# A change to a kernel

A Trainium2 kernel in raw Bass. Each change is traced through the code before it is run; then its result is given, and at the end why.

## The inputs

From the reference program:

~~~python
D_MODEL = 1024
BATCH = 1
SEQ = 256
DEPTH = 1
CHUNK = 64
N_HEADS_A = 4
HEAD_DIM_A = 64
WIDTH_A = N_HEADS_A * 2 * HEAD_DIM_A
Q_BLOCK = 128
N_HEADS_B = 8
HEAD_DIM_B = 64
WIDTH_B = N_HEADS_B * HEAD_DIM_B
N_PREV_CHUNKS = 8
REL_CLIP = 128
IN_COLS = 3 * WIDTH_A + 3 * WIDTH_B + 2 * D_MODEL
N_EXPERTS = 32
TOP_K = 4
D_FF = 1024
SWIGLU_ALPHA = 1.702
SWIGLU_LIMIT = 7.0
EXPERT_BLOCK = 128
DEEPNORM_ALPHA = (2 * DEPTH) ** 0.25
DEEPNORM_BETA = (8 * DEPTH) ** -0.25
LN_EPS = 1e-5
DEPTH_2 = 2
CONV_DIM = D_MODEL // 2
CONV_WIDTH = 3
HG_HEADS = 4
HG_DK = 128
HG_DV = (D_MODEL // 2) // HG_HEADS
HG_FDIM = HG_HEADS * HG_DK
HG_WIDTH = HG_HEADS * HG_DV
SB_HEADS = 16
SB_HEAD_DIM = D_MODEL // SB_HEADS
SB_WIDTH = SB_HEADS * SB_HEAD_DIM
D_FF_2 = 4 * D_MODEL
N_EVEN = (DEPTH_2 + 1) // 2
N_ODD = DEPTH_2 // 2
AB_IN = 3 * CONV_DIM + 2 * HG_FDIM + 2 * HG_WIDTH
AB_MIX = CONV_DIM + HG_WIDTH
EPS = 1e-6
_drawn_inputs = setup_inputs
def setup_inputs(seed=0):
    out = dict(first_inputs(seed))
    for name, value in second_inputs(seed + 1).items():
        if name != "x":
            out[name + "_2"] = value
    return out
def setup_inputs(seed=0):
    import zlib
    import numpy as np
    out = dict(_drawn_inputs(seed))
    spreads = {}
    factors = {'b_gate': 8.0,
     'lambda_q1': 24.707,
     'lambda_k1': 3.845,
     'lambda_q2': 4.682,
     'lambda_k2': 6.963,
     'subln_w': 5.234,
     'rel_bias': 8.0,
     'w_branch_b': 2.9,
     'b_router': 8.0,
     'b_exp_in': 8.0,
     'b_exp_out': 8.0,
     'norm_mix_2': 4.687,
     'norm_mlp_2': 23.16,
     'hg_norm_2': 64.0,
     'lb_logits_2': 7.597,
     'q_norm_2': 200.0,
     'k_norm_2': 200.0,
     'w_qkv_2': 8.0,
     'w_out_c_2': 8.0}
    for name, (base, spread) in spreads.items():
        noise = np.random.default_rng([zlib.crc32(name.encode()), seed]).standard_normal(out[name].shape)
        drawn = base * np.exp(spread * noise) if base else spread * noise
        out[name] = __import__('jax').numpy.asarray(drawn.astype(out[name].dtype))
    for name, factor in factors.items():
        out[name] = (out[name] * factor).astype(out[name].dtype)
    return out
~~~

## The kernel

This version passes the check below. Parts that the changes do not touch are left out, as marked.

~~~python
import math
from contextlib import ExitStack
import concourse.bass as bass
import concourse.mybir as mybir
F32 = mybir.dt.float32
F32R = mybir.dt.float32r
I32 = mybir.dt.int32
ALU = mybir.AluOpType
ACT = mybir.ActivationFunctionType
AX = mybir.AxisListType.X
ds = bass.ds
P = 128
D = 1024
S = 256
TT = S // P
KT = D // P
COLS = 512
CK = 4
RING = 4
AHEAD = 2
LOADED = AHEAD + RING
# ... lines 22 to 38 left out
        self.nc, self.ctx, self.dram = nc, ctx, dram
        self.chunk = 0
        self.chain = 0
        self.parts = 0
    def sb(self, name, shape, dt=F32, ctx=None):
        return (ctx or self.ctx).enter_context(self.nc.sbuf_tensor(name, shape, dt))
    def sem(self, name):
        return self.ctx.enter_context(self.nc.semaphore(name))
# ... lines 47 to 88 left out
        c.xth = c.sb("xth", [P, KT, S], F32R, ctx=early)
        c.xtl = c.sb("xtl", [P, KT, S], F32R, ctx=early)
# ... lines 91 to 97 left out
    c.psum = ctx.enter_context(nc.psum_tensor("banks", [P, 8, COLS], F32))
    c.bank = [c.psum[:, b, :] for b in range(8)]
    c.arrived = [c.sem(f"arrived{s}") for s in range(RING)]
    c.high_ready = c.sem("high_ready")
    c.low_ready = c.sem("low_ready")
# ... lines 103 to 109 left out
    c.silu = c.sb("silu_c", [P, KT, PANELS - 1 + GROUP])
    c.fold = c.sb("fold", [P, GROUP])
    c.summed = c.sem("mod_summed")
    c.folded = c.sem("mod_folded")
    c.mod_rows = nc.dram_tensor("mod_rows", [2 * PANELS, COLS], F32).ap()
# ... lines 115 to 122 left out
def load_chunk(c, sp, n, slot, src, whole=False):
    if not isinstance(n, int) or n >= RING:
        sp.wait_ge(c.used if whole else c.low_ready, n - RING + 1)
    sp.dma_start(c.raw[:, slot], src).then_inc(c.arrived[slot], 16)
# ... lines 127 to 139 left out
    rows = slice(h * CK // 2, (h + 1) * CK // 2)
# ... lines 141 to 147 left out
        for chunk, banks in ((n, first_banks), (n + 1, last_banks)):
# ... lines 149 to 154 left out
def multiply_rows(c, pe, n, slot, k0, banks, first, last, xh=None, xl=None, long=False, turn=None,
                  ks=range(CK)):
# ... lines 157 to 169 left out
def multiply_tile(c, pe, n, slot, k0, bank, m, first, done=None, last=True, turn=None):
    pe.wait_ge(c.low_ready, n + 1)
    toks = slice(m * P, m * P + P)
    for k in range(CK):
        if turn is not None and k % 2 == 0:
            pe.wait_ge(c.xl_ready, turn + FOR_ROWS.index((m, (k0 + k) // 2)) + 1)
        for j, (x, w) in enumerate(((c.xth, c.wh), (c.xth, c.wl), (c.xtl, c.wh))):
            mm = pe.matmul(bank[:, :], x[:, k0 + k, toks], w[:, slot, k], start=first and k == 0 and j == 0,
# ... lines 178 to 180 left out
def multiply_cols(c, pe, n, slot, k0, banks, first, last, xh=None, xl=None, turn=None, ready=(1, 2, 3, 4), half=None):
    xh, xl = xh or c.xth, xl or c.xtl
    pe.wait_ge(half or c.low_ready, 1 if half else n + 1)
    for k in range(CK):
# ... lines 185 to 188 left out
        for b in range(COLS // P):
            out = banks[b // 2][:, (b % 2) * S:(b % 2) * S + S]
            cols = slice(b * P, b * P + P)
            for j, (w, x) in enumerate(((c.wh, xh), (c.wh, xl), (c.wl, xh))):
                mm = pe.matmul(out, w[:, slot, k, cols], x[:, k0 + k, :],
# ... lines 194 to 196 left out
def linked(c, dve, ins):
    c.chain += 1
    ins.then_inc(c.vec_step, 1)
    dve.wait_ge(c.vec_step, c.chain)
# ... lines 201 to 205 left out
def layer_norm_dve(c, dve, v, x, gain, shift):
# ... lines 207 to 215 left out
    for m in range(TT):
        last = dve.scalar_tensor_tensor(x[:, m], x[:, m], c.mv[:, m, 0:1], gain, ALU.subtract, ALU.mult)
    linked(c, dve, last)
    dve.wait_ge(c.rs_ready, v + 1)
    for m in range(TT):
        last = dve.scalar_tensor_tensor(x[:, m], x[:, m], c.rs[:, m:m + 1], shift, ALU.mult, ALU.add)
    linked(c, dve, last)
def turn_pe(c, pe, v, x, banks, kt=KT):
# ... lines 224 to 229 left out
def turn_columns_pe(c, pe, x, at, banks, kt=4):
# ... lines 231 to 236 left out
def turn_act(c, act, v, banks, kt=KT, at=0):
# ... lines 238 to 241 left out
def turn_dve(c, dve, v, banks, kt=KT, at=0):
    for b in range(kt // 2):
        dve.wait_ge(c.xh_ready, v + b + 1)
        part = slice(at + 2 * b, at + 2 * b + 2)
        dve.tensor_tensor(c.xtl[:, part, :], banks[b][:, :].rearrange("p (k s) -> p k s", k=2),
                          c.xth[:, part, :].bitcast(F32), ALU.subtract).then_inc(c.xl_ready, 1)
def turned_all(c, pe, v, kt=KT):
    pe.wait_ge(c.xl_ready, v + kt // 2)
PANEL = 2
PANELS = 6 * D // COLS
GIVEN = 8
GIVEN_IN = (0, 0, 0, 0, 1, 1, 2, 1, 2, 1)
class ModPart:
    def __init__(self, c, layer, first, count, bank, rows, sums, name):
        self.layer, self.first, self.count, self.bank = layer, first, count, bank
        self.chunks = PANEL * count
        self.W = c.chunk
        c.parts += 1
        self.stored = 16 * c.parts
        self.number = c.parts
        self.sums = sums
        self.rows = rows
        self.loaded = c.sem(name + "bias_loaded")
        self.done = c.sem(name + "done")
        self.early = 0
        self.given = 0
    def number_of(self, j):
        return self.W + j - self.early
def ada_source(c, layer, j):
    return rows_cols(c.dram["ada_w_2"][layer], j % 2 * 512, j // 2 * COLS)
GROUP = 32
def mod_chunk(c, pe, part, j):
    if j >= part.chunks:
        return
    n = part.number_of(j)
    pe.wait_ge(c.arrived[n % RING], (n // RING + 1) * 16)
    mod_product(c, pe, part, j, c.raw[:, n % RING]).then_inc(c.used, 1)
def keep_busy(c, pe, bank, count):
    for _ in range(count):
        pe.matmul(bank[:, 0:P], c.ident[:, :], c.ident[:, :], start=True, stop=True, skip_group_check=True)
def mod_product(c, pe, part, j, rows):
    p, h = j // PANEL, j % PANEL
    for k in range(CK):
        mm = pe.matmul(c.bank[part.bank][k * GROUP:k * GROUP + GROUP, :],
# ... lines 286 to 289 left out
def mod_sums_dve(c, dve, part):
    dve.wait_ge(c.used, part.W + part.chunks - part.early)
    dve.tensor_copy(part.sums, c.bank[part.bank]).then_inc(c.summed, 1)
def mod_fold_pe(c, pe, part):
    pe.wait_ge(c.summed, part.number)
    pe.matmul(c.bank[part.bank][0:GROUP, :], c.fold[:, :], part.sums, start=True, stop=True
              ).then_inc(c.folded, 1)
def mod_passed(c, eng, split_ready, part):
    eng.wait_ge(c.used, part.W + part.chunks - part.early)
    eng.sem_inc(split_ready, part.chunks - part.early)
def mod_bias_load(c, act, part):
    lo = part.first * COLS
    act.dma_start(part.rows, c.dram["ada_b_2"][part.layer, lo:lo + part.count * COLS].rearrange(
        "(j n) -> j n", n=COLS)).then_inc(part.loaded, 16)
def mod_bias_dve(c, dve, part):
    dve.wait_ge(c.folded, part.number)
    dve.wait_ge(part.loaded, 16)
    dve.tensor_tensor(part.rows, c.bank[part.bank][0:part.count, :], part.rows, ALU.add).then_inc(part.done, 1)
def mod_turn_pe(c, pe, part, n):
    pe.wait_ge(part.done, 1)
# ... lines 310 to 320 left out
def mod_store_act(c, act, part):
    act.wait_ge(part.done, 1)
    row = part.layer * PANELS + part.first
    act.dma_start(c.mod_rows[row:row + part.count, :], part.rows).then_inc(c.mod_stored, 16)
# ... lines 325 to 329 left out
def phase_in(c):
    nc, d = c.nc, c.dram
    W = c.chunk
    panels = 10
    after = panels * 2
# ... lines 335 to 339 left out
    c.lam = c.sb("lam", [P, 4], ctx=c.mix)
# ... lines 341 to 347 stand in the diff
    x_loaded = [c.sem(f"x_loaded{m}") for m in range(TT)]
# ... lines 349 to 359 left out
    evacuated = c.sem("in_evacuated")
# ... lines 361 to 369 stand in the diff
        return sum(GIVEN_IN[0:p + 1])
    with ExitStack() as local, nc.Block() as block:
        with ExitStack() as early:
            given_rows = [c.sb("given0", [P, CK, COLS], ctx=early)]
            given_rows.append(c.sb("given1", [P, CK, COLS], ctx=early))
# ... lines 375 to 424 left out
        def _(pool):
# ... lines 426 to 430 left out
            def done(ins):
# ... lines 432 to 501 left out
        def _(dve):
# ... lines 503 to 531 left out
            def given_chunk(i):
# ... lines 533 to 540 left out
                for k in range(CK):
                    scale = c.silu[:, h * CK + k, PANELS - 1:PANELS]
# ... lines 543 to 550 left out
            for p in range(panels):
# ... lines 552 to 580 left out
                for b in range(2):
# ... lines 582 to 588 left out
                    else:
                        g = slice((p - 6) * COLS, (p - 5) * COLS)
                        last = dve.tensor_tensor(c.gates[:, b, g], banks[b][:, :], c.gates[:, TT - 1, g], ALU.add)
# ... lines 592 to 623 left out
ATTENDED = 2 * HA + HB
def load_first(c, sp, n):
    layer, e, which = first_chunks()[n]
# ... lines 627 to 631 left out
    units = ATTENDED
# ... lines 633 to 636 left out
    weighed = c.unit_weighed = c.sem("weighed")
    flipped = c.unit_flipped = c.sem("flipped")
    keyed = c.unit_keyed = c.sem("keyed")
    mixed = c.unit_mixed = c.sem("mixed")
    kept = c.unit_kept = c.sem("kept")
# ... lines 642 to 646 left out
    block = c.block
# ... lines 648 to 654 left out
        total = c.sb("total", [P, 2, 2], ctx=local)
# ... lines 656 to 659 left out
        part = c.first_part = ModPart(c, 0, 0, FIRST_MOD, 7, c.acts[0:FIRST_MOD, :, :].rearrange("p k s -> p (k s)"), a[:, 0].rearrange("p j s -> p (j s)"), "mod0a_")
        part.early = part.given = GIVEN
        W, after = part.W, part.chunks - GIVEN
        @block.sync
        def _(sp):
            wa, wb = d["w_branch_a"][0], d["w_branch_b"][0]
            for n in range(RING, after):
                load_chunk(c, sp, W + n, n % RING, ada_source(c, 0, GIVEN + n), True)
            for n in range(after, after + 4):
                load_chunk(c, sp, W + n, n % RING, rows_cols((wb, wa)[(n - after) // 2], 0, n % 2 * COLS), True)
            sp.wait_ge(maxed, units)
            load_first(c, sp, 1)
            for n in range(after + 4, after + LOADED):
                load_chunk(c, sp, W + n, n % RING, rows_cols(d["w_out"][0], 0, n % 2 * COLS))
                if n == after + 4:
                    sp.wait_ge(kept, units)
                    load_first(c, sp, 0)
            for j, name in enumerate(("ln1_g", "ln1_b")):
                sp.dma_start(norm[:, j, :], d[name][0].partition_broadcast(P)).then_inc(c.ln_loaded, 16)
# ... lines 679 to 855 left out
    c.place = c.sb("place", [P, TT, PASSES, E], ctx=c.moe)
# ... lines 857 to 859 left out
    W = c.chunk
    after = 8
# ... lines 862 to 876 left out
    block = c.block
# ... lines 878 to 887 left out
        before = c.sb("before", [P, P], ctx=local)
        ones = c.sb("ones", [P, P], ctx=local)
        number = c.sb("number", [P, E], ctx=local)
# ... lines 891 to 894 left out
        gate = c.sb("gate", [P, TT, TOPK], ctx=local)
# ... lines 896 to 901 left out
        def _(sp):
            for n in range(LOADED, after):
                load_chunk(c, sp, W + n, n % RING, rows_cols(w_out, 512, n % 2 * COLS))
            sp.wait_ge(c.mod_stored, first.stored)
            sp.wait_ge(c.mod_turned, 1)
            sp.wait_ge(merged, 4)
            load_first(c, sp, 2)
            for j in range(2):
                sp.wait_ge(c.low_ready, W + after - RING + 2 * j + 2)
                load_first(c, sp, 7 + j)
            for j in range(2):
                sp.wait_ge(c.used, W + after - RING + 2 * j + 2)
                load_first(c, sp, 3 + 2 * j)
                load_first(c, sp, 4 + 2 * j)
            load_first(c, sp, 9)
        @block.gpsimd
        def _(pool):
            pool.wait_ge(c.folded, 1)
            pool.memset(ones[:, :], 1.0).then_inc(tri_step, 1)
            pool.wait_ge(tri_step, 1)
            pool.affine_select(out=before[:, :], in_=ones[:, :], compare_op=ALU.is_gt, fill=0.0, base=0,
                               pattern=[[1, P]], channel_multiplier=-1).then_inc(tri_step, 1)
            pool.wait_ge(tri_step, 2)
            pool.iota(number[:, :], pattern=[[1, E]], base=0, channel_multiplier=0,
                      allow_small_or_imprecise_dtypes=True).then_inc(tri_step, 1)
            pool.iota(c.slot_number[:, :], pattern=[[0, 2], [1, CAP]], base=1, channel_multiplier=0,
                      allow_small_or_imprecise_dtypes=True).then_inc(tri_step, 1)
# ... lines 929 to 1141 left out
        def sem(signal):
            return c.sem("item_" + signal)
# ... lines 1144 to 1147 left out
        self.weighed = sem("weighed")
# ... lines 1149 to 1176 left out
        bank = c.bank[hid_banks(c, par) + g]
# ... lines 1178 to 1290 left out
def order_of(more, later=True):
# ... lines 1292 to 1300 left out
def phase_experts(c):
    nc, d = c.nc, c.dram
    W = c.chunk
# ... lines 1304 to 1311 left out
    c.weighed = c.sb("weighed", [P, TT, SLOTS], ctx=c.exp)
# ... lines 1313 to 1334 left out
    block = c.block
# ... lines 1336 to 1340 left out
    with ExitStack() as local:
# ... lines 1342 to 1427 left out
        def _(pe):
# ... lines 1429 to 1446 left out
            for m, h, rows in groups:
                pe.matmul(c.bank[2 * m + h], weight_t[rows], bias_out[rows], start=True, stop=False,
                          skip_group_check=True)
# ... lines 1450 to 1493 left out
def spill_bodies(c):
# ... lines 1495 to 1498 left out
    def items(eng, name, body):
        count = eng.alloc_register("spill_seq_" + name)
# ... lines 1501 to 1580 left out
def make_second(c):
    c.gate = c.sb("gate_rows", [P, 2, D], ctx=c.two)
    c.diag = c.sb("diag", [P, TT, P], ctx=c.two)
    c.ht = c.sb("ht", [P, KT, S], ctx=c.two)
    c.gain_cols = c.sb("gain_cols", [P, KT], ctx=c.two)
# ... lines 1586 to 1591 stand in the diff
    c.tile_used = c.sem("tile_used")
    c.tiles = 0
# ... lines 1594 to 1617 left out
    dve.tensor_scalar(c.diag[:, m, :], c.ident[:, :], c.rs[:, m:m + 1], None, ALU.mult).then_inc(c.h_ready, 1)
SCAN_MOD = 4
# ... lines 1620 to 1627 stand in the diff
    for name, count in SECOND:
        if k < count:
# ... lines 1630 to 1636 stand in the diff
                return rows_cols(c.dram[name][0], k % 2 * 512, AB_ORDER[k // 2] * COLS)
            if name in ("out_c_first", "out_c_last"):
                return rows_cols(c.dram["w_out_c_2"][0], 0 if name == "out_c_first" else 512, k * COLS)
            if name == "w_out_ab_2":
                return rows_cols(c.dram[name][0], k // 2 * 512, k % 2 * COLS)
            return rows_cols(c.dram[name][0], k % 2 * 512, k // 2 * COLS)
        k -= count
def taken_whole(c, n):
    k = n - c.second
    for name, count in SECOND:
# ... lines 1647 to 1654 left out
def load_static(c, sp, first, end):
    for n in range(c.chunk + first, c.chunk + end):
        load_chunk(c, sp, n, n % RING, static_source(c, n), taken_whole(c, n - RING))
# ... lines 1658 to 1680 left out
def chunks(t):
# ... lines 1682 to 1729 left out
def phase_project_ab(c):
    nc, d = c.nc, c.dram
    W = c.chunk
# ... lines 1733 to 1741 left out
    panels = 7
# ... lines 1743 to 1767 left out
    mod_rows = c.sb("mod1a_rows", [SCAN_MOD, COLS], ctx=cm)
    part = c.scan_part = ModPart(c, 1, 0, SCAN_MOD, 7, mod_rows[:, :], c.kk[1][:, 0:2].rearrange("p h s -> p (h s)"),
                                 "mod1a_")
    part.early = BEFORE
    part.W = c.chunk + 2 * panels
# ... lines 1773 to 1777 left out
    block = c.block
    if True:
        @block.sync
        def _(sp):
            for n in range(BEFORE):
                if n % 2 == 0:
                    sp.wait_ge(ring.used, free(EXPERT_SLOTS - 5 + n // 2))
                sp.dma_start(gap[:, n], ada_source(c, 1, n)).then_inc(gap_loaded[n // 2], 16)
                if n == 0:
                    for j, name in enumerate(("ln2_g", "ln2_b")):
                        sp.dma_start(c.ln2[:, j, :], d[name][0].partition_broadcast(P)).then_inc(c.ln2_loaded, 16)
            for n in range(RING):
                if n % 2 == 0:
                    sp.wait_ge(ring.used, free(EXPERT_SLOTS - 1 - RING // 2 + n // 2))
                load_chunk(c, sp, W + n, (W + n) % RING, static_source(c, W + n))
            spill_sp(sp)
            sp.wait_ge(c.moe_summed, 2)
            sp.wait_ge(c.mod_stored, c.first_part.stored)
            gate_load(c, sp, 0)
            load_static(c, sp, RING, 2 * panels + RING)
        @block.gpsimd
        def _(pool):
            pool.wait_ge(c.moe_summed, 2)
            steps = 0
            def done(x):
# ... lines 1803 to 1876 left out
        def _(dve):
# ... lines 1878 to 1902 left out
            for p in range(panels):
# ... lines 1904 to 1939 left out
                if p == 2:
# ... lines 1941 to 1945 left out
                    for back in (1, 2):
                        for k in range(4):
                            last = dve.scalar_tensor_tensor(c.ya[:, k, back:S], c.ac[:, k, 0:S - back],
# ... lines 1949 to 1974 left out
def phase_recur(c):
    nc, d = c.nc, c.dram
    W = c.chunk + PANEL * SCAN_MOD - BEFORE
    levels = len(WIDTHS)
    masked = c.sem("masked")
    summed = c.sem("summed")
# ... lines 1981 to 1983 left out
    block = c.block
    with ExitStack() as local:
        qq, kk, key = c.qq, c.kk, c.key
        kk0, kk1 = kk
        part = c.scan_part
        sq = c.sb("hsq", [P, TT, HG], ctx=local)
        @block.sync
        def _(sp):
            load_static(c, sp, RING, part.chunks - BEFORE + 4 + LOADED)
            sp.wait_ge(c.mod_stored, part.stored)
        @block.gpsimd
        def _(pool):
            for l in range(3, levels - 1):
                span_dve(c, pool, l)
# ... lines 1998 to 2025 left out
        def _(dve):
# ... lines 2027 to 2064 left out
            for m in range(TT):
                for h in range(HG):
                    head = slice(h * P, h * P + P)
                    last = dve.scalar_tensor_tensor(c.v[:, m, head], c.bank[4 + m][:, head], sq[:, m, h:h + 1],
# ... lines 2069 to 2087 left out
        def _(pe):
            def pairs(l):
# ... lines 2090 to 2094 left out
                for m in range(TT if l < levels - 1 else 1):
                    for h in range(HG):
                        m2 = m if l < levels - 1 else 1
                        mm = pe.matmul(c.bank[2 * (l % 2) + m][:, h * P:h * P + P], k[:, h, m * P:m * P + P],
                                       q[:, h, m2 * P:m2 * P + P], start=True, stop=True)
                mm.then_inc(c.paired, 1)
            def sums(l):
                pe.wait_ge(masked, l + 1)
                for m in range(TT if l < levels - 1 else 1):
                    for h in range(HG):
                        m2 = m if l < levels - 1 else 1
                        mm = pe.matmul(c.bank[4 + m2][:, h * P:h * P + P],
                                       c.h[:, l - levels + 2, (m * HG + h) * P:(m * HG + h + 1) * P],
                                       c.v[:, m, h * P:h * P + P], start=l < levels - 1 and h == 0, stop=True,
                                       skip_group_check=True)
# ... lines 2110 to 2126 left out
    c.chunk = W + 4
# ... lines 2128 to 2148 left out
        self.turn, self.order, self.lead, self.banks = turn, order, lead, banks
        self.layer, self.j = layer, j
# ... lines 2151 to 2170 left out
        part, toks = slice(2 * b, 2 * b + 2), slice(m * P, m * P + P)
# ... lines 2172 to 2208 left out
                                      (c.bank[1], c.bank[4], c.bank[5], c.bank[6])), 0, 0)
def qkv_entry(c):
# ... lines 2211 to 2216 stand in the diff
    c.square_ready = c.sem("square_ready")
    c.act_ready = c.sem("act_ready")
def phase_mlp(c, layer):
    nc, d = c.nc, c.dram
    W = c.chunk
    last_phase = layer == 1
    done = layer * 2 * QUARTERS
    entry = mlp_entry(c, layer)
    n_chunks = QUARTERS * QUARTER
    block = c.block
    with ExitStack() as local:
        c.h = c.sb(f"h_mlp{layer}", [P, TT, D], ctx=local)
        relu = c.sb(f"relu{layer}", [P, 2, CK, S], ctx=local)
# ... lines 2230 to 2235 stand in the diff
        def _(sp):
# ... lines 2237 to 2250 stand in the diff
            def quarter(i, more):
                def high_of(j):
                    if j < QUARTER or more:
                        split_high(c, act, i * QUARTER + (W + j), i * (QUARTER // RING) + ((W + j) // RING + 1),
                                   (W + j) % RING)
                for p in range(2):
                    high_of(2 * p + 2)
                    high_of(2 * p + 3)
                    act.wait_ge(c.used, i * QUARTER + (W + 2 * p + 2))
                    act.wait_ge(c.act_ready, i * 2 + (done + p + 1))
                    act.activation(relu[:, p], panel_banks(p), ACT.Relu).then_inc(c.relu_ready, 1)
                    act.wait_ge(c.relu_ready, i * 2 + (done + p + 3))
                    act.activation(ah[:, CK * p:CK * p + CK, :], relu[:, p], ACT.Square).then_inc(c.act_high, 1)
                for j in range(6, 10):
                    high_of(j)
# ... lines 2266 to 2268 left out
            if not last_phase:
                norm_act(c, act, 1, c.h, qkv_entry(c))
        @block.vector
        def _(dve):
            dve.sem_inc(c.act_ready, 2) if layer == 0 else None
            def quarter(i, more):
                def low_of(j):
                    if j < QUARTER or more:
                        split_low(c, dve, i * QUARTER + (W + j), (W + j) % RING)
# ... lines 2278 to 2283 stand in the diff
                    dve.wait_ge(c.square_ready, i * 2 + (done + p + 1))
                    dve.wait_ge(c.act_high, i * 2 + (done + p + 1))
                    part = slice(CK * p, CK * p + CK)
                    dve.tensor_tensor(al[:, part, :], square[:, :, :], ah[:, part, :].bitcast(F32), ALU.subtract
# ... lines 2288 to 2295 stand in the diff
                add_early_tile_dve(c, dve, banks, c.gate[:, 1])
                for h in range(2):
                    dve.wait_ge(c.used, W + n_chunks - 1 + h)
                    gate_add_dve(c, dve, 1, h, banks[h][1], c.gate[:, 1])
            else:
                gain_dve(c, dve, 1, 0)
                add_tiles_dve(c, dve, 1, W + n_chunks, banks, c.gate[:, 1], qkv_entry(c))
        @block.tensor
        def _(pe):
            for m in range(TT):
                scale_turn_tile_pe(c, pe, entry, TT + 2 * TT * layer, m)
            def quarter(i, first, last):
                for p in range(2):
                    pe.wait_ge(c.relu_ready, i * 2 + (done + p + 1))
                    for h in range(2):
                        j = 2 * p + h
                        multiply_cols(c, pe, i * QUARTER + (W + j), (W + j) % RING, h * CK,
                                      c.bank[4 + 2 * p:6 + 2 * p], h == 0, h == 1,
                                      turn=entry.turn if first and p == 0 else None, ready=BOTH_TILES)
                for h in range(2):
                    pe.wait_ge(c.act_ready, i * 2 + (done + h + 3))
                    for p in range(2):
                        j = 4 + 2 * h + p
                        if not (last and h == 1):
                            multiply_rows(c, pe, i * QUARTER + (W + j), (W + j) % RING, h * CK,
                                          (c.bank[p], c.bank[2 + p]), first and h == 0, False, ah, al, True)
                if last:
                    multiply_by_tiles(c, pe, i * QUARTER + (W + QUARTER - 2), CK, (c.bank[0], c.bank[2]),
                                      (c.bank[1], c.bank[3]), ah, al)
# ... lines 2325 to 2329 left out
SB = 16
SD = D // SB
def phase_qkv(c):
    nc, d = c.nc, c.dram
    W = c.chunk
    panels = 6
    gains_loaded = c.sem("gains_loaded")
    evacuated = c.qkv_evacuated = c.sem("qkv_evacuated")
# ... lines 2338 to 2344 stand in the diff
    c.v16 = c.sb("v16", [P, TT, D], ctx=cm)
    c.qt = c.sb("qt", [P, KT, S], ctx=cm)
    c.kt = c.sb("kt", [P, KT, S], ctx=cm)
    c.start = c.sb("start_sb", [P, S], ctx=cm)
    block = c.block
    with ExitStack() as local:
# ... lines 2351 to 2360 left out
        def _(sp):
            load_static(c, sp, LOADED, 2 * panels + RING)
        @block.gpsimd
        def _(pool):
            pool.wait_ge(c.x_ready, SEEN + 2 * SEEN_EACH)
            pool.memset(c.start[:, :], 0.0).then_inc(started, 1)
            pool.wait_ge(started, 1)
            pool.affine_select(out=c.start[:, :], in_=c.start[:, :], compare_op=ALU.not_equal, fill=1.0, base=P - 1,
                               pattern=[[-1, S]], channel_multiplier=1).then_inc(started, 1)
            pool.wait_ge(started, 2)
        @block.scalar
        def _(act):
            for j, name in enumerate(("q_norm_2", "k_norm_2")):
                act.dma_start(gain[:, j, :], d[name][0].partition_broadcast(P)).then_inc(gains_loaded, 16)
            for p in range(panels):
                for n in split_with(p):
                    high(c, act, W + n)
                if p in (1, 3):
# ... lines 2379 to 2382 left out
                    act.wait_ge(head_rv, t + 1)
# ... lines 2384 to 2390 stand in the diff
        @block.vector
        def _(dve):
            for p in range(panels):
                if p == 1:
                    dve.wait_ge(gains_loaded, 32)
                    linked(c, dve, dve.tensor_scalar(gain[:, 0], gain[:, 0], SD ** -0.5, None, ALU.mult))
# ... lines 2397 to 2421 left out
        def _(pe):
# ... lines 2423 to 2433 left out
            for p in range(panels):
# ... lines 2435 to 2439 left out
                if p in (3, 5):
                    t = p // 2 - 1
                    pe.wait_ge(normed, t + 1)
                    for k in range(KT):
                        if t == 1 and k % 2 == 0:
                            pe.wait_ge(qk_kept, k // 2 + 1)
# ... lines 2446 to 2448 left out
                        if k % 2:
                            x.then_inc(qk_turned, 1)
    c.chunk += 2 * panels
def phase_stick(c):
# ... lines 2453 to 2459 stand in the diff
    swept = c.sem("swept")
    weighed = c.unit_weighed
    flipped = c.unit_flipped
    keyed = c.unit_keyed
    mixed = c.unit_mixed
    kept = c.unit_kept
    edge = c.sem("edge")
    o_high = c.sem("o_high")
    first_used = c.sem("out_c_first_used")
    block = c.block
    with ExitStack() as local:
        c.h = c.sb("h_stick", [P, TT, D], ctx=local)
        beta = c.sb("beta", [P, 3, 2, S], ctx=local)
        rest = c.sb("one_minus_beta", [P, 2, 2, S + 1], ctx=local)
# ... lines 2474 to 2488 stand in the diff
            pool.wait_ge(scored, ATTENDED + 1)
            for m in range(TT):
                pool.memset(rest[:, m, :, P * (m + 1):P * (m + 1) + 1], 0.0).then_inc(edge, 1)
        @block.tensor
        def _(pe):
            def scores(u):
# ... lines 2495 to 2497 left out
                for j in range(2):
                    half = slice(j * 64, j * 64 + 64)
                    mm = pe.matmul(c.bank[2 * m + j][:, 0:w], c.qt[half, u // 2, m * P:m * P + P],
                                   c.kt[half, u // 2, 0:w], start=True, stop=True)
                mm.then_inc(scored, 1)
            def flip(u):
                pe.wait_ge(weighed, ATTENDED + u + 1)
                if u >= 2:
                    pe.wait_ge(keyed, ATTENDED + u - 1)
                for j in range(2):
                    for k in range(u % 2 + 1):
                        t = pe.transpose(c.bank[4 + u % 2][:, (2 * j + k) * P:(2 * j + k) * P + P],
# ... lines 2510 to 2522 stand in the diff
            pe.wait_ge(c.qkv_evacuated, 6)
            pe.wait_ge(c.qk_kept, KT // 2 + 1)
            scores(0)
            for u in range(units):
# ... lines 2527 to 2538 stand in the diff
            pe.wait_ge(broken, units - 1)
# ... lines 2540 to 2546 stand in the diff
            first_half(1, 0)
            first_half(1, 1, first_used)
            mod_turn_pe(c, pe, part, 2)
            pe.wait_ge(kept, ATTENDED + units)
            multiply_by_tiles(c, pe, W, CK, c.bank[0:2], c.bank[2:4])
        @block.scalar
        def _(act):
            mod_bias_load(c, act, part)
            def split(u):
                z = c.psum[:, 2 * (u % 2):2 * (u % 2) + 2, 0:width(u)]
                act.wait_ge(scored, ATTENDED + u + 1)
                if u >= 3:
                    act.wait_ge(flipped, ATTENDED + u - 2)
# ... lines 2560 to 2562 left out
                act.activation(rest[:, u % 2, :, 0:width(u)], z, ACT.Sigmoid, scale=-1.0).then_inc(broken, 1)
            def key(u):
                act.wait_ge(flipped, ATTENDED + u + 1)
                if u >= 2:
                    act.wait_ge(mixed, ATTENDED + u - 1)
                w = width(u)
                act.activation(at[:, u % 2].rearrange("p (j k) -> p j k", j=2)[:, :, 0:w],
                               c.bank[4 + u % 2].rearrange("p (j k) -> p j k", j=2)[:, :, 0:w], ACT.Copy
# ... lines 2571 to 2585 stand in the diff
            high(c, act, W + 1)
            act.wait_ge(c.mod_stored, part.stored)
# ... lines 2588 to 2594 left out
        def _(dve):
            dve.wait_ge(edge, TT)
            def weigh(u):
                w = width(u)
                dve.wait_ge(broken, u + 1)
                if u >= 1:
                    dve.wait_ge(weighed, ATTENDED + u)
                for j in range(2):
                    x = dve.tensor_tensor_scan(later[:, j, 0:w][:, ::-1], rest[:, u % 2, j, 1:w + 1][:, ::-1],
                                               c.start[:, S - w:S][:, ::-1], 0.0, ALU.mult, ALU.add)
                x.then_inc(swept, 1)
                dve.wait_ge(swept, u + 1)
                b = beta[:, u % 3, :, 0:w]
# ... lines 2608 to 2624 stand in the diff
            mod_keep_dve(c, dve, part, 2)
            gain_dve(c, dve, 1, 1)
            dve.wait_ge(c.mod_loaded, 64)
            low(c, dve, W + 2)
            add_tiles_dve(c, dve, 2, W + 2, (c.bank[0:2], c.bank[2:4]), c.gate[:, 0], mlp_entry(c, 1))
            low(c, dve, W + 3)
    c.chunk = W + 2
# ... lines 2632 to 2634 left out
    def _(sp):
        seen = SEEN + 3 * SEEN_EACH
        for m in range(TT):
            for h in range(2):
                cols = slice(h * COLS, h * COLS + COLS)
                sp.wait_ge(c.x_ready, seen + 2 * m + h + 1)
                sp.dma_start(out[0, m * P:m * P + P, cols], c.x[:, m, cols]).then_inc(stored, 16)
        sp.wait_ge(stored, 2 * 16 * TT)
# ... lines 2643 to 2688 left out
~~~

## The check

Each version is built for the chip and then run in the instruction-level simulator with its race detector on. The run must end, and the outputs must be finite and agree with the reference within bounds. A version can fail by a data race, a semaphore race, a deadlock, NaN or inf, wrong values, a read of memory that it has not written, or a refusal by the build. The simulator fills memory that was never written with NaN and refuses most reads of bytes that still belong to an earlier tile. The race detector takes semaphore waits and drains, with what follows from them, as order. Queue order serves between TensorE's matmuls and transposes, except in the row-tile case below; on another engine it does not order a compute instruction's write after an earlier compute instruction's read, whatever the distance. It also counts as data races, when nothing orders them, two engines on one PSUM bank and 32-partition quadrant, reads included; two matmuls from different row tiles of one tiling mode into one bank and quadrant; and two Pool instructions in which different Q7 cores both read or both write the same 16 partitions, the cores being counted from each operand's start partition. A wait on an engine's compute instruction covers its earlier compute instructions. Most reads of SBUF or PSUM bytes last written under another tensor's name are refused, padding included.

## Change 1, to the kernel above

~~~diff
--- before.py
+++ after.py
@@ -341,7 +341,7 @@
     prod = c.at[:, 0, 256:256 + 2 * DA].rearrange("p (j n) -> p j n", j=2)
     cv, sig = [c.stats[:, m].rearrange("p a b -> p (a b)")[:, 0:KT] for m in range(TT)]
     c_loaded = c.sem("c_loaded")
-    silu_zero = c.sem("silu_zero")
+    silu_zero = c.silu_zero = c.sem("silu_zero")
     silu_step = c.silu_step = c.sem("silu_step")
     lam_step = c.sem("lam_step")
     rel_rows = nc.dram_tensor("rel_rows", [HB, 512], F32).ap()
@@ -361,9 +361,9 @@
     gates_ready = c.gates_ready = c.sem("gates_ready")
     kinds = "TTNTTNNNNN"
     outs = [c.qka[:, 0], c.qka[:, 1], c.va, c.qkb[:, 0], c.qkb[:, 1], c.vb]
-    given_loaded = [c.sem(f"given_loaded{i}") for i in range(2)]
+    given_loaded = c.given_loaded = [c.sem(f"given_loaded{i}") for i in range(2)]
     c.given_taken = c.sem("given_taken")
-    given_added = c.sem("given_added")
+    given_added = c.given_added = c.sem("given_added")
     selector = c.mod_cols[:, 1, 0:PANELS - 1 + GROUP]
     given_sums = [c.at[:, m] for m in range(2)]
     def given_last(p):
@@ -1586,6 +1586,7 @@
     c.ss = c.sb("ss2", [P, TT], ctx=c.two)
     c.half_ss = c.sb("half_ss", [P, 2, TT], ctx=c.two)
     c.first_ss = c.sb("first_ss", [P, TT], ctx=c.two)
+    c.selector = c.sb("late_selector", [P, STICK_MOD - 1 + GROUP], ctx=c.two)
     c.x_ready = c.sem("x_ready")
     c.squared = c.sem("squared")
     c.h_ready = c.sem("h2_ready")
@@ -1620,8 +1621,9 @@
 STICK_MOD = PANELS - SCAN_MOD
 MOD_LEVELS = (0, 1, 2, 3, 6, 7)
 BEFORE = 2
+LATE = 16
 SECOND = (("w_in_ab_2", 14), ("mod1c", PANEL * SCAN_MOD - BEFORE), ("w_out_ab_2", 4), ("mlp0", 32),
-          ("w_qkv_2", 12), ("out_c_first", 2), ("mod1b", PANEL * STICK_MOD), ("out_c_last", 2), ("mlp1", 32))
+          ("w_qkv_2", 12), ("out_c_first", 2), ("mod1b", PANEL * STICK_MOD - LATE), ("out_c_last", 2), ("mlp1", 32))
 AB_ORDER = (0, 1, 2, 3, 4, 6, 5)
 def static_source(c, n):
     k = n - c.second
@@ -1630,7 +1632,7 @@
             if name == "mod1c":
                 return ada_source(c, 1, BEFORE + k)
             if name == "mod1b":
-                return ada_source(c, 1, SCAN_MOD * PANEL + k)
+                return ada_source(c, 1, SCAN_MOD * PANEL + LATE + k)
             if name in ("mlp0", "mlp1"):
                 return mlp_source(c, int(name[3]), k // 8, k % 8)
             if name == "w_in_ab_2":
@@ -2211,6 +2213,38 @@
     return Entry(34, FOR_ROWS, 2, (c.bank[4:8], c.bank[4:8]), 1, 0)
 QUARTERS = 4
 QUARTER = 8
+def late_chunk_dve(c, dve, j):
+    if j >= LATE:
+        return
+    p, h = j // PANEL, j % PANEL
+    dve.wait_ge(c.given_loaded[j % 2], 16 * ((GIVEN + j) // 2 + 1))
+    for k in range(CK):
+        scale, rows, total = c.silu[:, h * CK + k, PANELS - 1:PANELS], c.late_in[:, j % 2, k], c.late_sums[p]
+        if h == 0 and k == 0:
+            x = dve.tensor_scalar(total, rows, scale, None, ALU.mult)
+        else:
+            if k == 0:
+                dve.wait_ge(c.given_taken, GIVEN + j)
+            x = dve.scalar_tensor_tensor(total, rows, scale, total, ALU.mult, ALU.add)
+        if k < CK - 1:
+            linked(c, dve, x)
+    x.then_inc(c.given_taken, 1)
+def late_load(c, sp, j):
+    if j >= LATE:
+        return
+    if j >= 2:
+        sp.wait_ge(c.given_taken, GIVEN + j - 1)
+    sp.dma_start(c.late_in[:, j % 2], ada_source(c, 1, SCAN_MOD * PANEL + j)).then_inc(c.given_loaded[j % 2], 16)
+def late_select_pe(c, pe, part):
+    pe.wait_ge(c.given_taken, GIVEN + LATE)
+    pe.wait_ge(c.silu_zero, 5)
+    panels = LATE // PANEL
+    for p in range(panels):
+        g = p % CK
+        mm = pe.matmul(c.bank[7][g * GROUP:g * GROUP + GROUP, :],
+                       c.selector[:, STICK_MOD - 1 - p:STICK_MOD - 1 - p + GROUP], c.late_sums[p],
+                       start=p < CK, stop=LATE == part.chunks and p >= panels - CK, skip_group_check=True)
+    mm.then_inc(c.given_added, 1)
 def make_mlp(c):
     c.relu_ready = c.sem("relu_ready")
     c.act_high = c.sem("act_high")
@@ -2230,6 +2264,11 @@
         square = c.sb(f"square{layer}", [P, CK, S], ctx=local)
         ah = c.sb(f"act_h{layer}", [P, KT, S], F32R, ctx=local)
         al = c.sb(f"act_l{layer}", [P, KT, S], F32R, ctx=local)
+        if layer == 0:
+            c.late_in = c.sb("late_in", [P, 2, CK, COLS], ctx=local)
+            late = c.sb("late_sums", [P, STICK_MOD - 2, COLS], ctx=local)
+            c.late_sums = [late[:, p] for p in range(STICK_MOD - 2)] + [c.gate[:, 0, h * COLS:h * COLS + COLS]
+                                                                        for h in range(2)]
         def panel_banks(p):
             return c.psum[:, 4 + 2 * p:6 + 2 * p, :].rearrange("q b (k s) -> q (b k) s", k=2)
         @block.sync
@@ -2237,14 +2276,27 @@
             def load(i, q, j):
                 load_chunk(c, sp, i * QUARTER + (W + q * QUARTER + j), (W + j) % RING,
                            mlp_source(c, layer, i + q, j))
-            with sp.Fori(0, QUARTERS - 1) as i:
-                for j in range(LOADED, QUARTER):
-                    load(i, 0, j)
-                for j in range(LOADED):
-                    load(i, 1, j)
-            for n in range(n_chunks - QUARTER + LOADED, n_chunks + LOADED):
-                if not last_phase or n < n_chunks:
+            if last_phase:
+                with sp.Fori(0, QUARTERS - 1) as i:
+                    for j in range(LOADED, QUARTER):
+                        load(i, 0, j)
+                    for j in range(LOADED):
+                        load(i, 1, j)
+                for n in range(n_chunks - QUARTER + LOADED, n_chunks):
                     load_chunk(c, sp, W + n, (W + n) % RING, static_source(c, W + n))
+                return
+            late_load(c, sp, 0)
+            late_load(c, sp, 1)
+            for n in range(LOADED, n_chunks + LOADED):
+                load_chunk(c, sp, W + n, (W + n) % RING, static_source(c, W + n))
+                for late in {7: (2, 3), 1: (-1,), 3: (0,), 5: (1,)}.get(n % QUARTER, ()):
+                    late_load(c, sp, 5 * (n // QUARTER) + late)
+        @block.gpsimd
+        def _(pool):
+            if layer == 0:
+                pool.memset(c.selector[:, :], 0.0).then_inc(c.silu_zero, 1)
+                pool.wait_ge(c.silu_zero, 4)
+                pool.memset(c.selector[:, STICK_MOD - 1:STICK_MOD], 1.0).then_inc(c.silu_zero, 1)
         @block.scalar
         def _(act):
             act.sem_inc(c.relu_ready, 2) if layer == 0 else None
@@ -2278,6 +2330,9 @@
                 for p in range(2):
                     low_of(2 * p + 2)
                     low_of(2 * p + 3)
+                    for late in ((0, 1), (2,))[p]:
+                        if not last_phase:
+                            late_chunk_dve(c, dve, 5 * i + late)
                     dve.wait_ge(c.relu_ready, i * 2 + (done + p + 3))
                     dve.wait_ge(c.act_ready, i * 2 + (done + p + 2))
                     dve.tensor_tensor(square[:, :, :], relu[:, p], relu[:, p], ALU.mult).then_inc(c.square_ready, 1)
@@ -2288,8 +2343,14 @@
                                       ).then_inc(c.act_ready, 1)
                 for j in range(6, 10):
                     low_of(j)
-            with dve.Fori(0, QUARTERS - 1) as i:
-                quarter(i, True)
+                    if not last_phase and j % 2:
+                        late_chunk_dve(c, dve, 5 * i + 3 + j // 9)
+            if last_phase:
+                with dve.Fori(0, QUARTERS - 1) as i:
+                    quarter(i, True)
+            else:
+                for i in range(QUARTERS - 1):
+                    quarter(i, True)
             quarter(QUARTERS - 1, not last_phase)
             banks = (c.bank[0], c.bank[2]), (c.bank[1], c.bank[3])
             if last_phase:
@@ -2338,7 +2399,7 @@
     squares = c.sem("head_squares")
     head_rv, head_rs = c.sem("head_rv"), c.sem("head_rs")
     normed = c.sem("head_normed")
-    qk_turned = c.sem("qk_turned")
+    qk_turned = c.qk_turned = c.sem("qk_turned")
     qk_kept = c.qk_kept = c.sem("qk_kept")
     started = c.sem("start_step")
     cm = c.sbctx
@@ -2384,7 +2445,7 @@
                     act.activation(ss[:, :], ss[:, :], ACT.Sqrt).then_inc(head_rs, 1)
                 if p in (3, 5):
                     t = p // 2 - 1
-                    for b in range(4):
+                    for b in range(4) if t == 0 else (0, 1, 3):
                         act.wait_ge(qk_turned, 4 * t + b + 1)
                         act.activation((c.qt, c.kt)[t][:, 2 * b:2 * b + 2, :],
                                        c.bank[4 + b].rearrange("p (k s) -> p k s", k=2), ACT.Copy).then_inc(qk_kept, 1)
@@ -2453,7 +2514,7 @@
     nc, d = c.nc, c.dram
     A = c.chunk
     c.chunk += 2
-    W = c.chunk + PANEL * STICK_MOD
+    W = c.chunk + PANEL * STICK_MOD - LATE
     units = SB
     scored = c.unit_scored
     broken = c.sem("broken")
@@ -2474,15 +2535,16 @@
         later = c.sb("later", [P, 2, S], ctx=local)
         at = c.sb("weights_t", [P, 2, 512], ctx=local)
         mod_rows = c.sb("mod1b_rows", [STICK_MOD, COLS], ctx=local)
-        part = ModPart(c, 1, SCAN_MOD, STICK_MOD, 7, mod_rows[:, :], later[:, :, :].rearrange("p j s -> p (j s)"), "mod1b_")
+        part = ModPart(c, 1, SCAN_MOD, STICK_MOD, 4, mod_rows[:, :], c.late_sums[0], "mod1b_")
         def width(u):
             return P * (u % 2 + 1)
-        mixture = c.bank[6][:, 0:P]
+        def mixture(u):
+            return c.bank[6 + u % 2][:, 0:P]
         def place(t, u):
             return t[:, u // 2, u % 2 * P:u % 2 * P + P]
         @block.sync
         def _(sp):
-            load_static(c, sp, RING - 2, part.chunks + 2 + LOADED)
+            load_static(c, sp, RING - 2, part.chunks - LATE + 2 + LOADED)
             sp.wait_ge(c.mod_stored, part.stored)
         @block.gpsimd
         def _(pool):
@@ -2510,13 +2572,17 @@
                                          beta[:, u % 3, j, k * P:k * P + P], c.ident[:, :])
                 t.then_inc(flipped, 1)
             def mix(u):
+                if u >= 2:
+                    pe.wait_ge(kept, ATTENDED + u - 1)
+                if u == 1:
+                    pe.wait_ge(part.done, 1)
+                if u < units - 2:
+                    keep_busy(c, pe, c.bank[6 + u % 2], 1)
                 pe.wait_ge(keyed, ATTENDED + u + 1)
-                if u >= 1:
-                    pe.wait_ge(kept, ATTENDED + u)
                 for k in range(u % 2 + 1):
                     for j in range(2):
                         v0 = (u // 2 * 2 + j) * SD
-                        mm = pe.matmul(mixture[j * SD:j * SD + SD], c.v16[:, k, v0:v0 + SD],
+                        mm = pe.matmul(mixture(u)[j * SD:j * SD + SD], c.v16[:, k, v0:v0 + SD],
                                        at[:, u % 2, (2 * j + k) * P:(2 * j + k) * P + P],
                                        start=k == 0, stop=k == u % 2, skip_group_check=True)
                 mm.then_inc(mixed, 1)
@@ -2527,12 +2593,17 @@
                 if u + 1 < units:
                     scores(u + 1)
                 if u == 0:
+                    pe.wait_ge(c.qk_kept, KT // 2 + 3)
+                    late_select_pe(c, pe, part)
+                if u == 2:
                     pe.wait_ge(c.qk_kept, KT)
-                mod_chunk(c, pe, part, u)
                 if u >= 2:
                     mix(u - 2)
                 if u >= 1:
                     flip(u - 1)
+                if u == 1:
+                    pe.wait_ge(c.summed, part.number)
+                    pe.matmul(c.bank[7][0:GROUP, :], c.fold[:, :], part.sums, start=True, stop=True).then_inc(c.folded, 1)
             def first_half(p, m, done=None):
                 multiply_tile(c, pe, A + p, (A + p) % RING, 0, c.bank[2 * p + m], m, True, done, last=False)
             pe.wait_ge(kept, ATTENDED + units // 2)
@@ -2540,7 +2611,6 @@
             first_half(0, 0)
             mix(units - 2)
             flip(units - 1)
-            mod_fold_pe(c, pe, part)
             first_half(0, 1, first_used)
             mix(units - 1)
             pe.wait_ge(broken, units)
@@ -2571,15 +2641,17 @@
                                ).then_inc(keyed, 1)
             def keep_high(u):
                 act.wait_ge(mixed, ATTENDED + u + 1)
-                act.activation(place(c.xth, u), mixture, ACT.Copy).then_inc(o_high, 1)
+                act.activation(place(c.xth, u), mixture(u), ACT.Copy).then_inc(o_high, 1)
             for u in range(units + 1):
                 if u < units:
                     split(u)
+                if u == 0:
+                    act.activation(c.kt[:, 4:6, :], c.bank[6].rearrange("p (k s) -> p k s", k=2), ACT.Copy
+                                   ).then_inc(c.qk_kept, 1)
                 if u >= 2:
                     keep_high(u - 2)
                 if u >= 1:
                     key(u - 1)
-            mod_passed(c, act, c.high_ready, part)
             mod_store_act(c, act, part)
             high(c, act, W)
             keep_high(units - 1)
@@ -2608,17 +2680,20 @@
                 dve.tensor_tensor(b, b, later[:, :, 0:w], ALU.mult).then_inc(weighed, 1)
             def keep_low(u):
                 dve.wait_ge(o_high, u + 1)
-                dve.tensor_tensor(place(c.xtl, u), mixture, place(c.xth, u).bitcast(F32), ALU.subtract
+                dve.tensor_tensor(place(c.xtl, u), mixture(u), place(c.xth, u).bitcast(F32), ALU.subtract
                                   ).then_inc(kept, 1)
             for u in range(units):
                 weigh(u)
+                if u == 0:
+                    dve.wait_ge(c.given_added, GIVEN // PANEL + 1)
+                    dve.tensor_copy(part.sums, c.bank[7]).then_inc(c.summed, 1)
+                if u == 1:
+                    dve.wait_ge(c.folded, part.number)
+                    dve.wait_ge(part.loaded, 16)
+                    dve.tensor_tensor(part.rows, c.bank[7][0:part.count, :], part.rows, ALU.add).then_inc(part.done, 1)
                 if u >= 2:
                     keep_low(u - 2)
-            mod_passed(c, dve, c.low_ready, part)
-            dve.wait_ge(weighed, ATTENDED + units)
-            mod_sums_dve(c, dve, part)
             keep_low(units - 2)
-            mod_bias_dve(c, dve, part)
             low(c, dve, W)
             keep_low(units - 1)
             low(c, dve, W + 1)
~~~

### Trace

1. Hunks in order.
- Phase_in: `silu_zero`, `given_loaded` and `given_added` become attributes of `c`.
- make_second: new `late_selector`, [128, 39], in `c.two`.
- Schedule: `LATE = 16`; `mod1b` falls to 8*2-16 = 0 ring chunks; its source is shifted.
- New functions: `late_chunk_dve`, `late_load`, `late_select_pe` (bank 7).
- phase_mlp, layer 0: `late_in`, `late_sums`, and the tail `c.gate[:, 0]`; SP and DVE loops unrolled; two Pool memsets.
- phase_qkv: ACT copies bank 6 of kt later.
- phase_stick: W moves, part.bank 7 to 4, mixture alternates banks 6 and 7; sums, fold and bias move to u = 0 and u = 1; `mod_passed` is dropped.

2. Late chunk coverage. DVE takes 5i, 5i+1, 5i+2, then at j = 7 5i+3 and at j = 9 5i+4. For i = 0..2 that is 0..14; i = 3 gives 15, and 16 upward return. SP issues 0, 1; n=7: 2, 3; n=9: 4; n=11: 5; n=13: 6; n=15: 7, 8; n=17: 9; n=19: 10; n=21: 11; n=23: 12, 13; n=25: 14; n=27: 15; n=29 returns. Every chunk is issued once and taken once.

3. Can SP and DVE block each other? `load_chunk` n waits for the low part of n-4; `late_load` j waits for chunk j-2.
First trip: n=7 needs low 3, done at p=0. Late 2 needs chunk 0 and late 3 needs chunk 1, both taken at p=0. DVE lows 4 and 5, which arrived earlier, then takes chunk 2. n=8 and n=9 need lows 4 and 5; late 4 needs chunk 2, already taken when DVE reaches j=9.
Middle: chunk 7 at i=1, p=1 is issued after n=15, which needs low 11, done at p=0; it also needs chunk 5.
Last: chunk 15 is issued after n=27, which needs low 23 and chunk 13, both finished in i=2; DVE lows 26 and 27 arrive first. No cycle.

4. Counts. `16 * ((GIVEN + j) // 2 + 1)` with j=0 gives 80, one load past four earlier ones; GIVEN = 8 makes four per semaphore. Chunk j+2 is not issued before chunk j is taken, so only one DMA is in flight per semaphore. `GIVEN + j - 1` for j=2 is 9, meaning chunk 0 is taken. Accumulation is guarded by `linked` inside a chunk and `wait_ge(c.given_taken, GIVEN + j)` across halves. `linked` has constant targets, and DVE layer 0 is now a Python loop, so they do not repeat. The totals before this phase, silu_zero 3 and given_added 4, are in lines left out.

5. Does `late_sums` survive its `local` closing? Offsets from the mlp local base: h 8192, relu 16384, square 20480, ah 28672, al 36864, late_in 53248, late_sums from 53248 to 65536. Afterwards, if the same base is reused: v16, qt, kt 24576, start 25600; stick h 33792, beta 39936, rest 4112 bytes to 44048 (44064 padded), later 46112, at 50208, mod_rows 52256. That ends 992 bytes below late_sums. The qkv local has 27648 bytes of room, and its tensors are mostly left out. Nothing printed overlaps, and the reads go by the name that wrote the bytes.

6. Is the first DMA into `late_in` ordered after recur's tensors? SP has by then issued mlp chunk 5, which waits for the low part of mlp chunk 1. The stick form of that tail places this low after `add_tiles_dve`, and the add needs the final matmuls. The recur tail itself is left out.

7. `c.gate[:, 0]` holds totals 6 and 7, written from late chunk 12. In mlp0 the printed adds use `c.gate[:, 1]`, and the new gate rows come only after part's rows are stored, which follows part.done, folded, summed and given_added. The PE read is finished by then.

8. Selector. Column 7 is one; the slice from 7-p has its one at index p. p=0 covers 7..38, exactly 32 columns. Groups 0..3 occupy separate quadrants with start for p < 4; p = 4..7 add to those. The Trainium skill's PSUM page says the zero region is bank by quadrant, so no start clears another group. Every one of the 128 rows of bank 7 is written before `tensor_copy`. The fold overwrites rows 0..31 after `wait_ge(c.summed, ...)`, and the bias add follows `folded`.

9. Bank 6 and the kt copy. ACT gives qk_kept 5, 6, 7 in qkv, the last after qk_turned 8, which covers bank 6's transposes. PE waits 7 before writing bank 7. It waits 8 at u=2 before mix(0) writes bank 6, `keep_busy` included. The first score needing kt 4 or 5 is scores(8), later. Flip(0) in bank 4 is safe after 7.

10. mix on alternating banks. mix(2) waits kept ATTENDED+1, so keep_low(0) has read bank 6. mix(1) waits part.done before touching bank 7, hence after DVE's last mod read. mix(15) waits kept ATTENDED+14, which is keep_low(13). `keep_busy` stands after those waits. The `at` slots remain guarded by ACT's wait on mixed.

11. Deadlock in the first stick trips? PE u=0: scores 0 and 1, select; ACT split(0) and the kt copy; DVE weigh(0), copy. PE u=1: scores(2), flip(0), fold. DVE weigh(1), then bias add. PE u=2: mix(0) needs key(0), issued in ACT trip 1. PE u=3: mix(1) needs part.done, given in DVE trip 1 before keep_low. All move.

12. Ring numbers. W = A+2. qkv loads through A+3, stick loads A+4 through A+9, mlp chunks 0..5, matching LOADED. With zero mod chunks there is nothing to pass to low_ready or high_ready, so dropping both `mod_passed` calls agrees with W. Slots keep their remainder because 16 is a multiple of 4. How `used` accounts for A and A+1 is left out, but it no longer counts mod chunks on either side.

13. part.bank 4 remains for the row turning. Flip(14) was the last bank-4 writer, and mix(14) waited for key(14), its reader, before `mod_turn_pe`. Flip(15) is in bank 5. So the turn is clear of ACT.

14. Added space is 16384+12288 bytes beside mlp0's 36864; the full total cannot be formed. Operands are F32 SBUF with [P, 1] scalars, legal for DVE.

15. Weighing. No printed line yields a fault. The riskiest new access is PE's late read of `late_sums` after its scope closed, closed by the 52256 against 53248 layout; the remaining doubts are the hidden qkv local, the total space, and the totals 3 and 4. The forecast is a pass.

Verdict before the run: it passes the check (chance of passing: 77 in 100).

### Result

The version passed the check.

## Why change 1 passed

A near version failed with a data race:

~~~text
PsumBankConflict: PSUM bank conflict (core 0): PE WRITE(banks) and the earlier DVE READ(banks) both use PSUM bank 6, partitions 0-31, and nothing orders them: the earlier instruction is DVE instruction #1012 and engine PE is only synchronized with DVE instructions through #1008.
Prior Instruction I-10882 : DVE TensorTensor wait:S[o_high]>=1 out=[dt.float32r@xtl_set:[[2048, 128], [1, 128]]] in=[dt.float32@banks_set+3072:[[4096, 128], [1, 128]], dt.float32@xth_set:[[2048, 128], [1, 128]]] op=AluOpType.subtract  update:S[kept]++1
[cut]
~~~

From that version to this one (the hunks that bear on the fault; 9 others are left out):

~~~diff
--- before.py
+++ after.py
@@ -2533,11 +2536,9 @@
         at = c.sb("weights_t", [P, 2, 512], ctx=local)
         mod_rows = c.sb("mod1b_rows", [STICK_MOD, COLS], ctx=local)
-        sums = c.late_sums[0]
-        part = ModPart(c, 1, SCAN_MOD, STICK_MOD, 7, mod_rows[:, :], sums[:, :], "mod1b_")
-        part.early = part.given = LATE
+        part = ModPart(c, 1, SCAN_MOD, STICK_MOD, 4, mod_rows[:, :], c.late_sums[0], "mod1b_")
         def width(u):
             return P * (u % 2 + 1)
         def mixture(u):
-            return c.bank[6][:, u % 2 * P:u % 2 * P + P]
+            return c.bank[6 + u % 2][:, 0:P]
         def place(t, u):
             return t[:, u // 2, u % 2 * P:u % 2 * P + P]
@@ -2572,7 +2573,11 @@
                 t.then_inc(flipped, 1)
             def mix(u):
-                pe.wait_ge(keyed, ATTENDED + u + 1)
                 if u >= 2:
                     pe.wait_ge(kept, ATTENDED + u - 1)
+                if u == 1:
+                    pe.wait_ge(part.done, 1)
+                if u < units - 2:
+                    keep_busy(c, pe, c.bank[6 + u % 2], 1)
+                pe.wait_ge(keyed, ATTENDED + u + 1)
                 for k in range(u % 2 + 1):
                     for j in range(2):
~~~

The easiest place to break is the hand-over of the mixture's PSUM bank between PE and its readers. Here `return c.bank[6 + u % 2][:, 0:P]` puts mix(0) in bank 6 and mix(1) in bank 7. mix(2), the next writer of bank 6, first passes `pe.wait_ge(kept, ATTENDED + u - 1)`, which is ATTENDED+1 and means keep_low(0) has read it. mix(1) has no kept wait and needs none for bank 6; `pe.wait_ge(part.done, 1)` protects bank 7 from DVE's modulation reads.

The near version had the same kept distance with `return c.bank[6][:, u % 2 * P:u % 2 * P + P]`, so both units shared bank 6 in different columns. The message names the DVE side: a subtract with `S[o_high]>=1` reading `banks_set+3072` (6*512), which is keep_low(0). The PE writer is not named; likely mix(1), which there waited only for `keyed`.

The rule that decides it is that two engines must not touch one bank and 32-partition quadrant unordered, disjoint columns included. The message gives the bank and the partitions; that disjoint columns do not help is stated by the Trainium skill's PSUM page. The kernel before the change used one bank but waited `kept, ATTENDED + u` from u = 1.

On a chip. No chip run of this version is shown, and a pass in the simulator leaves that open.

The trace in hindsight. The forecast was right. Step 10 decided it: it gives mix(2) the wait ATTENDED+1 and mix(15) the wait ATTENDED+14, and places `keep_busy` after them; step 9 covers the first use of banks 6 and 7. Step 5's layout assumed the same base and left the qkv local open; step 6 leaned on the stick tail for the recur tail; step 13 guessed that the left-out part of `mod_turn_pe` uses part.bank; the totals 3 and 4 in step 4 rested on left-out lines. The pass settles these in the simulator, along with the unsummed space of step 14. The last step ranked the late read of `late_sums` as riskiest; the near version points to the mixture banks.

To carry over. When a wait for a PSUM reader is relaxed from one unit back to two, check that neighbouring units lie in different banks or quadrants; different columns of one bank still conflict.
